# A change to a kernel

A Trainium2 kernel in Tile. Each change is traced through the code before it is run; then its result is given, and at the end why.

## The inputs

From the reference program:

~~~python
D_MODEL = 1024
BATCH = 1
SEQ = 512
DEPTH = 2
N_EVEN = (DEPTH + 1) // 2
N_ODD = DEPTH // 2
M_WIDTH = D_MODEL // 2
M_HEADS = 4
M_HEAD_DIM = M_WIDTH // M_HEADS
M_CONV = 4
QKV_BLOCK = 4
M_CHUNK = 64
S_WIDTH = D_MODEL // 2
S_GROUP = 16
S_GROUPS = S_WIDTH // S_GROUP
S_STATE = 64
DT_MIN = 1e-3
DT_MAX = 1e-1
IN_EVEN = 2 * M_WIDTH + S_WIDTH
MIX_EVEN = M_WIDTH + S_WIDTH
H_EXPAND = 128
H_HEADS = D_MODEL // H_EXPAND
H_WIDTH = H_HEADS * H_EXPAND
H_CHUNK = 64
IN_ODD = 4 * H_WIDTH
D_FF = -(-8 * D_MODEL // (3 * 256)) * 256
EPS = 1e-6
kernel_name = 'hybrid_mlstm_s5_hgrn2_trunk'
~~~

The reference program's inputs, by name, type and shape:

~~~text
x: float32 [1, 512, 1024]
norm_g: float32 [2, 4, 1024]
ab_w_in: float32 [1, 1024, 1536]
ab_conv_w: float32 [1, 4, 512]
ab_conv_b: float32 [1, 512]
ab_wq: float32 [1, 128, 4, 4]
ab_wk: float32 [1, 128, 4, 4]
ab_wv: float32 [1, 128, 4, 4]
ab_w_if: float32 [1, 1536, 8]
ab_b_if: float32 [1, 8]
ab_mh_gain: float32 [1, 512]
ab_skip: float32 [1, 512]
ab_a_re: float32 [1, 32, 64]
ab_a_im: float32 [1, 32, 64]
ab_log_dt: float32 [1, 32]
ab_b_re: float32 [1, 32, 64, 16]
ab_b_im: float32 [1, 32, 64, 16]
ab_c_re: float32 [1, 32, 16, 64]
ab_c_im: float32 [1, 32, 16, 64]
ab_d: float32 [1, 512]
ab_w_glu: float32 [1, 512, 512]
ab_b_glu: float32 [1, 512]
ab_w_out: float32 [1, 1024, 1024]
c_w_in: float32 [1, 1024, 4096]
c_lb_raw: float32 [2, 1024]
c_g_gain: float32 [1, 1024]
c_w_out: float32 [1, 1024, 1024]
ffn_w1: float32 [2, 1024, 2816]
ffn_w3: float32 [2, 1024, 2816]
ffn_w2: float32 [2, 2816, 1024]
~~~

## The kernel

This version passes the check below. Parts that the changes do not touch are left out, as marked.

~~~python
from contextlib import ExitStack
import numpy as np
import concourse.bacc as bacc
import concourse.bass as bass
import concourse.tile as tile
from concourse import mybir
from concourse.bass_utils import run_bass_kernel_spmd
F32 = mybir.dt.float32
F32R = mybir.dt.float32r
BF16 = mybir.dt.bfloat16
AF = mybir.ActivationFunctionType
ALU = mybir.AluOpType
PSUM = bass.MemoryType.PSUM
T = 512
D = 1024
KD = 8
EPS = 1e-6
WARM = 9
# ... lines 19 to 24 stand in the diff
ORDER = "f0 q0 f1 q1 v0 f2 q2 f3 q3 g0 g1 v1 f4 q4 f5 q5 g2 f6 q6 g3 f7 q7 g4 g5 g6 g7".split()
ENDS = (27, 95, 135)
ELSEWHERE = [i + j for i in ENDS for j in range(3)]
BANKS = {"mm": 4, "s": 2, "m": 2}
def table(**k):
    r, o = {}, 0
    for n, w in k.items():
# ... lines 32 to 37 left out
class Sched:
    def __init__(self, nc):
        self.nc = nc
        self.fr = dict(pe=0.0, v=0.0, a=0.0, g=0.0, d=0.0)
# ... lines 42 to 46 left out
        self.alone = False
    def spawn(self, gen, wake=0.0, prio=1):
        self.n += 1
        self.tasks.append([wake, prio, self.n, gen, None, None, 0.0])
    SLACK = 1.8
    def on(self, eng, t=0.0):
        return ["v" if eng == "tt" and self.alone else eng.replace("tt", "g"), t]
    def signal(self, key, t):
        self.ev[key] = t
    def run(self):
        while self.tasks:
            now = self.fr["pe"]
            best = None
            for t in self.tasks:
                if t[4] is not None:
# ... lines 62 to 65 left out
                w = max(t[0], t[6], 0.0 if t[5] is None else self.fr[t[5]] - self.SLACK)
                key = (max(w, now), t[1], w, t[2])
                if best is None or key < best[0]:
                    best = (key, t, w)
            if best is None:
                raise RuntimeError("tasks wait for " + str([t[4] for t in self.tasks]))
            t = best[1]
            self.fr["pe"], self.w = best[0][0], best[2]
            self.cur = t
# ... lines 75 to 94 left out
        self.fr[eng] = s + cost
# ... lines 96 to 103 left out
    def mm(self, out, lhsT, rhs, start=True, stop=True, after=0.0, beside=False):
        p = 4 if lhsT.dtype == F32 else 1
        n = 12 if beside else max(self._n(out), 32 * p)
        self.nc.tensor.matmul(out, lhsT=lhsT, rhs=rhs, start=start, stop=stop, skip_group_check=True)
        return self._go("pe", after, p * n / 2400.0 + 0.003)
    def tp(self, out, in_, ident, after=0.0):
        self.nc.tensor.transpose(out, in_, ident)
        return self._go("pe", after, 0.107)
    def act(self, out, in_, func=AF.Copy, scale=1.0, bias=0.0, after=0.0):
        x = (0 if isinstance(scale, float) else 0.093) + (0 if isinstance(bias, float) else 0.093)
        t = self.SETS.get(func, self.table)
        if t != self.table:
            self.table = t
            self.nc.scalar.preload_act_table_set(t)
            self.fr["a"] = max(self.fr["a"], self.w) + 1.29
        self.nc.scalar.activation(out=out, in_=in_, func=func, scale=scale, bias=bias)
        return self._go("a", after, self._n(out) / 1200.0 + 0.08 + x)
    def tt(self, out, in0, in1, op, after=0.0, eng="v"):
        n = self._n(out)
        if eng == "v" or self.alone and op != ALU.pow:
            self.nc.vector.tensor_tensor(out=out, in0=in0, in1=in1, op=op)
            return self._go("v", after, n / 960.0 + 0.07)
        self.nc.gpsimd.tensor_tensor(out=out, in0=in0, in1=in1, op=op)
        return self._go("g", after, n * (0.00176 if op == ALU.mult and len(in0.shape) > 2 else 0.0022) + (0.2 + 0.17 * n if op == ALU.pow else 0.1))
    def ts(self, out, in0, s1, op0, s2=None, op1=ALU.bypass, after=0.0, eng="v"):
        n = self._n(out)
        e = self.nc.vector if eng == "v" else self.nc.gpsimd
        e.tensor_scalar(out=out, in0=in0, scalar1=s1, scalar2=s2, op0=op0, op1=op1)
        return self._go(eng, after, n / 1530.0 + (0.065 if isinstance(s1, float) else 0.12) if eng == "v" else n * 0.00096 + 0.1)
    def stt(self, out, in0, scalar, in1, op0, op1, after=0.0):
        self.nc.vector.scalar_tensor_tensor(out=out, in0=in0, scalar=scalar, in1=in1, op0=op0, op1=op1)
        return self._go("v", after, self._n(out) / 960.0 + 0.13)
    def scan(self, out, d0, d1, op0, op1, after=0.0):
        self.nc.vector.tensor_tensor_scan(out, d0, d1, 0.0, op0, op1)
        return self._go("v", after, self._n(out) / 480.0 + 0.07)
    def zero(self, out, value=0.0):
        self.nc.gpsimd.memset(out, value)
        return self._go("g", 0.0, self._n(out) * 0.0009 + 0.05)
    def dma(self, out, in_, after=0.0, mb=0.0):
# ... lines 143 to 145 left out
class Weights:
# ... lines 147 to 150 left out
        self.S, self.pool, self.chunks = S, pool, chunks
        self.raw, self.t, self.place = {}, {}, {}
        self.used = 0
        self.bias = 0.5
    def load(self, i, after=0.0):
# ... lines 156 to 159 left out
        r = self.pool.tile([128, 1024], F32, name="wraw", tag="wraw", bufs=self.RB)
        ts = []
# ... lines 162 to 167 left out
    def task(self):
        S = self.S
        ring = []
        for i in range(len(self.chunks)):
# ... lines 172 to 190 left out
            r, n, ts = self.raw.pop(i)
            for j, (c, t) in enumerate(zip(self.pieces(i, n), ts)):
                if t > S.fr["pe"]:
                    yield t
                t1 = S.act(h[:, c], r[:, c], after=t)
# ... lines 196 to 212 left out
class Kernel:
    def __init__(self, ctx, tc, a, out):
        self.ctx, self.tc, self.nc, self.a, self.out = ctx, tc, tc.nc, a, out
        self.S = Sched(tc.nc)
        self.cst = ctx.enter_context(tc.tile_pool(name="cst", bufs=1))
        self.per = ctx.enter_context(tc.tile_pool(name="per", bufs=1))
        self.wp = ctx.enter_context(tc.tile_pool(name="wp", bufs=1))
        self.ps = ctx.enter_context(tc.tile_pool(name="ps", bufs=4, space=PSUM))
        self.nbank = dict.fromkeys(BANKS, 0)
        self.X = self.per.tile([128, KD, 516], F32, name="X")
        self.Y = self.per.tile([128, KD, T], F32, name="Y")
# ... lines 224 to 237 left out
    def alloc(self, tag):
        return (yield from self.allocs(tag, 1))[0]
    def allocs(self, tag, count):
        n0 = self.nbank[tag]
        self.nbank[tag] += count
        r = []
        for n in range(n0, n0 + count):
            if n >= BANKS[tag]:
                yield ("free", tag, n - BANKS[tag])
            r.append((self.ps.tile([128, 512], F32, name=f"b{tag}{n}", tag=tag, bufs=BANKS[tag]), ("free", tag, n)))
# ... lines 248 to 259 left out
    def pt(self, tag, shape=(128, 512), dt=F32, bufs=1):
        return self.per.tile(list(shape), dt, name=tag, tag=tag, bufs=bufs)
    def consts(self):
        S, nc, c = self.S, self.nc, self.cst
# ... lines 264 to 274 left out
        self.tx = [0.0] * KD
        t1 = S.dma(p1, a["p1"], mb=0.1)
        self.t1 = t1
# ... lines 278 to 280 left out
        def late():
# ... lines 282 to 285 left out
            t = S.dma(self.setb.rearrange("p (r x) -> p r x", r=2)[:, :, 0:512],
                      a["s5bc"].rearrange("p (r x) -> p r x", r=2), mb=0.52)
            S.signal("setb", t)
# ... lines 289 to 295 left out
        S.spawn(late(), prio=0)
        S.nc.scalar.preload_act_table_set(S.SETS[AF.Sin])
        S.table = S.SETS[AF.Sin]
        self.mean = c.tile([128, 1], F32, name="mean")
        self.one = c.tile([128, 1], F32, name="one")
        self.mhalf = c.tile([128, 4], F32, name="mhalf")
        z = self.pt("xl7")
        S.zero(z)
        ps = self.ps.tile([128, 512], F32, name="warm", tag="m", bufs=BANKS["m"])
        for _ in range(WARM):
            S.mm(ps, z[:, 0:128].bitcast(F32R), z.bitcast(F32R))
# ... lines 307 to 321 stand in the diff
        t = S.ts(r[:, :nt], ps[:, :nt], EPS, ALU.add, after=t)
        self.free(key)
        t = S.tt(q[:, :nt], r[:, :nt], self.mhalf[:, :nt], ALU.pow, after=t, eng="g")
        return q, t
    def rstd_rows(self, q, nt, tag, strided=False, after=0.0):
        S = self.S
        yield "p2"
        yield after
        ps, key = yield from self.alloc("m")
        for i in range(nt):
            t = S.mm(ps[:, 128 * i:128 * i + 128], q[:, i:i + 1].to_broadcast([128, 128]), self.ident, after=after)
        yield t
        if tag is None:
            return ps[:, :128 * nt], t
        rb = self.pt(tag) if isinstance(tag, str) else tag
        if strided:
            t = S.act(rb.rearrange("p (c s) -> p s c", s=nt), ps[:, :128 * nt].rearrange("p (s c) -> p s c", s=nt),
                      after=t)
        else:
            t = S.act(rb, ps[:, :128 * nt], after=t)
        self.free(key)
        return rb, t
    def prod(self, ps, chunk, xh, xl, ks, cols, first=True, last=True, kofs=0):
        S = self.S
# ... lines 346 to 348 left out
        for j, k in enumerate(ks):
# ... lines 350 to 353 left out
            S.mm(ps, h[:, w, :], xl[k][:, cols], start=False, stop=False)
            t = S.mm(ps, l[:, w, :], xh[k][:, cols], start=False, stop=z)
            yield t
    def full(self, xh, xl, nk, evac, need=None, k0=0):
        S = self.S
        i = self.W.take()
        yield ("w", i)
        ps, key = yield from self.alloc("mm")
        if need is None:
            for t in self.prod(ps, i, xh, xl, range(k0, k0 + nk), slice(0, T), kofs=k0):
                yield 0
        else:
            for k in range(nk):
                yield need[k]
                for t in self.prod(ps, i, xh, xl, [k0 + k], slice(0, T), first=k == 0, last=k == nk - 1, kofs=k0):
                    yield 0
        self.W.release(i)
        S.spawn(self.evac(evac(ps, slice(0, T), t), key), wake=t, prio=1.3)
    def start4(self, evacs, ready):
        S = self.S
# ... lines 374 to 393 left out
    def out_phase(self, xh, xl, nk, src, dst, gi=None, nxt=None, need=None, k0=0):
        S = self.S
# ... lines 396 to 406 left out
        acc, accs = None, []
        self.fin = [None] * KD
        def ev(ps, cols, t, m):
# ... lines 410 to 413 left out
            alone = m >= KD - (2 if nxt is None else 1) if hf else False
# ... lines 415 to 423 left out
            elif not alone:
                sq = self.pt(f"n{2 + m % 2}")
                t = S.act(sq[:, cols], self.y[m][:, cols], AF.Square, after=t)
                t = S.tt(acc[:, cols], acc[:, cols], sq[:, cols], ALU.add, after=t, eng="v" if m >= KD - 2 else "g")
            else:
                sq = self.rj if m == KD - 1 else self.pt("n4")
# ... lines 430 to 452 left out
    def junction(self, accs, cols, gi, nxt):
        S = self.S
# ... lines 455 to 457 left out
        rb, t = yield from self.rstd_rows(q, 2, self.rj[:, cols] if nxt or not hf else None, after=t)
# ... lines 459 to 470 left out
        for k in range(KD + 2):
            yield t
            if k < KD:
                if hf == 0:
                    self.xh[k] = self.pt(f"xh{k}", dt=F32R)
                    self.xl[k] = self.pt(f"xl{k}", dt=F32R)
                tmp = self.jt[k % 4 // 2][:, 256 * (k % 2):256 * (k % 2) + 256]
                tk[k] = S.stt(tmp, self.y[k][:, cols], self.ng[:, l, i, k:k + 1], rb, ALU.mult, ALU.mult, after=t)
            if 0 < k <= KD:
                j = k - 1
                xk = self.x[j][:, cols]
                tmp = self.jt[j % 4 // 2][:, 256 * (j % 2):256 * (j % 2) + 256]
                tk[j] = S.tt(xk, xk, tmp, ALU.add, after=tk[j])
# ... lines 484 to 486 left out
            t = max(t, S.fr["v"] - 0.6)
        S.signal(("half", gi), t)
        if hf == 1:
            S.spawn(self.prenorm(nxt), wake=max(S.fr["g"], S.fr["v"], self.tsq))
    def finish(self, rb, cols, t):
        S = self.S
        for k in range(0, KD, 2):
            tk = []
            for j in (k, k + 1):
                yield t
                xk, tmp = self.x[j][:, cols], self.fin[j][:, cols]
                tk.append((xk, tmp, S.tt(tmp, self.y[j][:, cols], rb, ALU.mult, after=t)))
            for (xk, tmp, t1), eng in zip(tk, "gg" if k == 2 else "gv"):
                t1 = S.tt(xk, xk, tmp, ALU.add, after=t1, eng=eng)
            S.dma(self.out[:, k:k + 2, cols], self.X[:, k:k + 2, cols], after=max(S.fr["g"], t1), mb=0.26)
            t = max(t, S.fr["v"] - 0.6)
    def operand(self, k, cols, nxt, tk):
        S = self.S
        xk = self.x[k][:, cols]
        h, l = self.xh[k][:, cols], self.xl[k][:, cols]
        g = self.ng[:, nxt[0], nxt[1], k:k + 1]
        t1 = S.act(h, xk, scale=g, after=tk)
        if k == 0:
            S.act(self.acc2[:, cols], xk, AF.Square, after=tk)
        else:
            sq = self.pt(f"n{2 + k % 2}")
            self.tsq = S.act(sq[:, cols], xk, AF.Square, after=tk)
            if k < KD - 1 or not cols.start:
                S.tt(self.acc2[:, cols], self.acc2[:, cols], sq[:, cols], ALU.add, after=self.tsq)
        def low():
            t2 = S.stt(l, xk, g, h.bitcast(F32), ALU.mult, ALU.subtract, after=t1)
            if k == KD - 1 and cols.start:
                self.tsq = S.tt(self.acc2[:, cols], self.acc2[:, cols], sq[:, cols], ALU.add, after=self.tsq)
            S.signal((nxt, k, cols.start // 256), t2)
        return low
    def startup(self, nxt):
# ... lines 523 to 529 stand in the diff
            h = self.xh[k] = self.pt(f"xh{k}", dt=F32R)
            l = self.xl[k] = self.pt(f"xl{k}", dt=F32R)
            t = S.act(h, self.x[k], scale=g, after=self.tx[k])
            yield t
            t = S.stt(l, self.x[k], g, h.bitcast(F32), ALU.mult, ALU.subtract, after=t)
            S.signal((nxt, k, 1), t)
            S.spawn(self.square(k, nxt), prio=1.05)
# ... lines 537 to 559 stand in the diff
        self.rb = rb
        S.signal(("rb", nxt), t)
    def ffn(self, l, nxt):
        S = self.S
        me = (l, 2)
        with_pool = self.tc.tile_pool(name=f"ffn{l}", bufs=1)
        fp = with_pool.__enter__()
# ... lines 567 to 570 left out
        def ev1(j):
            def f(ps, cols, t):
                yield ("rb", me)
                a1 = fp.tile([128, T], F32, name="a1", tag="a1", bufs=3)
                t = S.tt(a1, ps, self.rb, ALU.mult, after=t)
# ... lines 576 to 580 left out
        def ev3(j, pos):
            def f(ps, cols, t):
                yield ("rb", me)
                a3 = fp.tile([128, T], F32, name="a3", tag="a3", bufs=2)
                t = S.tt(a3, ps, self.rb, ALU.mult, after=t)
# ... lines 586 to 590 left out
                t1 = S.act(gh[j], a3, after=t)
                yield t1
                t = S.tt(gl[j], a3, gh[j].bitcast(F32), ALU.subtract, after=t1)
# ... lines 594 to 596 left out
        for p, nk in enumerate(PARTS):
# ... lines 598 to 600 left out
            if p == 0:
                yield from self.start4(todo[:4], me)
                todo = todo[4:]
            for e in todo:
                yield from self.full(self.xh, self.xl, KD, e)
# ... lines 606 to 610 left out
        S, c = self.S, self.cst
# ... lines 612 to 627 left out
    def mixer1(self, nxt):
        S = self.S
        me = (1, 0)
        pool = self.tc.tile_pool(name="mix1", bufs=1)
        fp = pool.__enter__()
# ... lines 633 to 672 left out
        def evg(h):
            def f(ps, cols, t):
# ... lines 675 to 689 left out
                t1 = S.act(oh[h], a, after=t)
# ... lines 691 to 700 left out
        def gates():
            for h in range(8):
# ... lines 703 to 712 left out
                t1 = S.act(d, a, AF.Ln, after=t)
# ... lines 714 to 741 left out
        def head(h, em, d, b, dec, t4, t6):
# ... lines 743 to 766 left out
            st = w2("st", 1, (128, 8, 128))
# ... lines 768 to 771 left out
            for c in (0, 1, 3, 5, 2, 4, 6):
                pp = slice(64 * (c % 2), 64 * (c % 2) + 64)
# ... lines 774 to 796 left out
            sq = self.pt("n6")
# ... lines 798 to 820 left out
        S.spawn(gates(), prio=1)
        S.spawn(heads(), prio=1)
        ev = dict(f=evf, q=evq, g=evg)
        for o in ORDER[4:]:
# ... lines 825 to 829 left out
            for j in range(4):
# ... lines 831 to 834 left out
                for kk, t_ in order if j < 3 else sorted(order, key=lambda o: o[1]):
                    k = 2 * j + kk
                    ps, key = bs[t_]
                    c = slice(128 * t_, 128 * t_ + 128)
                    S.mm(ps, self.xh[k][:, c], wh[:, 512 * kk:512 * kk + 512], start=k == 0, stop=False, after=tw)
                    S.mm(ps, self.xh[k][:, c], wl[:, 512 * kk:512 * kk + 512], start=False, stop=False)
                    t = S.mm(ps, self.xl[k][:, c], wh[:, 512 * kk:512 * kk + 512], start=False, stop=k == KD - 1)
                    yield 0
                    if k == KD - 1:
                        S.spawn(self.evac(evv(t_, n)(ps, None, t), key), wake=t)
                self.W.release(i)
        def put():
            yield ("hd", 7)
            for j, tags in enumerate((("v0", "v1"), ("v2", "v3"), ("st", "xw"))):
                self.W.put(ENDS[2] + j, fp, tags, D)
        S.spawn(put())
        yield from self.out_phase(oh, ol, KD, None, None, (1, 1), nxt, need=[("out1", h) for h in range(8)])
        pool.__exit__(None, None, None)
    def angle(self, r, th, k):
        S = self.S
        S.ts(k, th, 1.0 / TWO_PI, ALU.mult, MAGIC, ALU.add)
        S.ts(k, k, MAGIC, ALU.subtract)
        S.stt(r, k, -C1, th, ALU.mult, ALU.add)
        S.stt(r, k, -C2, r, ALU.mult, ALU.add)
        S.stt(r, k, -C3, r, ALU.mult, ALU.add)
    def sincos(self, sn, cs, r, k, outs=None):
        S = self.S
        S.ts(r, r, 6.28, ALU.min, -6.28, ALU.max)
        t = S.act(k, r, AF.Sin, scale=0.5, after=S.fr["v"])
        t = S.act(sn, r, AF.Sin, scale=0.25, after=t)
        yield t
        S.stt(cs, k, -2.0, k, ALU.mult, ALU.mult, after=t)
        S.stt(sn, sn, -2.0, sn, ALU.mult, ALU.mult)
        S.ts(sn, sn, 2.0, ALU.mult, 2.0, ALU.add)
        for so, co, e in outs or [(sn, cs, None)]:
            c = (slice(None),) * 2 + (e,) if outs else slice(None)
            S.ts(co, cs[c], 1.0, ALU.add)
            S.tt(so, sn[c], k[c], ALU.mult)
    def s5_setup(self, fp):
        S, nc = self.S, self.nc
        w = lambda n, sh: fp.tile(list(sh), F32, name=n)
        tmp = [fp.tile([128, 512], F32, name=f"set{i}", tag=f"t{i}") for i in (2, 3, 4)]
        par = self.p1("s5").rearrange("p (i g) -> p i g", i=3)
        bri = self.setb[:, 0:512].rearrange("p (r g e) -> p r g e", r=2, g=16)
# ... lines 879 to 887 stand in the diff
        sm = w("s5sm", (128, 14, 16))
        dt, th, mag, r, k, sn, cs, ar, ai, x1, x2, gr, gi, rho = [sm[:, i, :] for i in range(14)]
        are, aim = par[:, 0], par[:, 1]
        nc.vector.memset(k, float(np.float32(np.e)))
        def exp(o, x):
            t = S.tt(o, k, x, ALU.pow, after=max(td, S.fr["v"]), eng="g")
            S.ts(x2, x, float(1.0 - np.float32(np.e) / np.e), ALU.mult, 1.0, ALU.add)
# ... lines 895 to 913 stand in the diff
        yield from exp(mag, x1)
        yield S.on("v")
        self.angle(r, th, ar)
        yield S.on("v")
        yield from self.sincos(sn, cs, r, k)
        yield S.on("v")
# ... lines 920 to 923 left out
        S.tt(ar, mag, cs, ALU.mult)
        S.tt(ai, mag, sn, ALU.mult)
        yield S.on("v")
        S.ts(x1, ar, -1.0, ALU.add)
        S.tt(gi, ai, are, ALU.mult)
        S.tt(gr, x1, are, ALU.mult)
        S.tt(x1, x1, aim, ALU.mult)
        S.tt(cs, ai, aim, ALU.mult)
        yield S.on("v")
        S.tt(gi, gi, x1, ALU.subtract)
# ... lines 934 to 941 stand in the diff
        S.ts(k, r, 12288.0, ALU.add)
        S.ts(k, k, 12288.0, ALU.subtract)
        S.tt(x1, r, k, ALU.subtract)
        ei = self.sel[:, 32:56].unsqueeze(1).broadcast_to([128, 16, 24])
        b24 = lambda z: z.unsqueeze(2).broadcast_to([128, 16, 24])
        yield S.on("v")
        S.tt(q24, b24(k), ei, ALU.mult)
        S.ts(k24, q24, 1.0 / TWO_PI, ALU.mult, MAGIC, ALU.add)
        yield S.on("v")
        S.ts(k24, k24, MAGIC, ALU.subtract)
        S.stt(r24, k24, -C1, q24, ALU.mult, ALU.add)
        yield S.on("v")
        S.tt(q24, b24(x1), ei, ALU.mult)
        S.stt(r24, k24, -C2, r24, ALU.mult, ALU.add)
# ... lines 956 to 972 stand in the diff
        g1 = gr.unsqueeze(2).broadcast_to([128, 16, 16])
        g2 = gi.unsqueeze(2).broadcast_to([128, 16, 16])
        S.tt(A1, g1, bri[:, 0], ALU.mult)
        S.tt(B1, g2, bri[:, 1], ALU.mult)
        yield S.on("v")
        S.tt(A2, g1, bri[:, 1], ALU.mult)
        S.tt(B2, g2, bri[:, 0], ALU.mult)
        yield S.on("v")
# ... lines 981 to 988 stand in the diff
            p, q = pc[:, :, :, (e - 1) // 2], pc[:, :, :, e // 2]
            S.tt(x1, p[:, 0], q[:, 0], ALU.mult)
            S.tt(x2, p[:, 1], q[:, 1], ALU.mult)
            S.tt(cs, p[:, 0], q[:, 1], ALU.mult)
            yield S.on("v")
            S.tt(dt, p[:, 1], q[:, 0], ALU.mult)
            S.tt(pc[:, 0, :, e], x1, x2, ALU.subtract)
            t = S.tt(pc[:, 1, :, e], cs, dt, ALU.add)
            S.act(pb[:, :, :, 3 - e], pc[:, :, :, e - 1], after=t)
        S.tt(rho, mag, mag, ALU.mult)
# ... lines 999 to 1021 stand in the diff
        kd = self.tts[:, 1024:1536].rearrange("p (g u q) -> p g u q", g=16, u=2)
        ci = [cri[:, 0].rearrange("p g e -> p (g e)"), nci]
        S.ts(nci, cri[:, 1].rearrange("p g e -> p (g e)"), -1.0, ALU.mult)
        self.WB = [[None] * 4, [None] * 4]
        def turn(q, t):
            yield "p2"
            for i in range(2):
                wb = fp.tile([128, 4, 128], F32, name=f"WB{i}{q}", tag=f"S{1 + i}{q}")
                self.WB[i][q] = wb
                ps, key = yield from self.alloc("s")
                for p in range(4):
                    tp = S.tp(ps[:, 128 * p:128 * p + 128], m1[i][q][:, p, :], self.ident, after=t)
                yield tp
                S.act(wb, ps.rearrange("p (g x) -> p g x", x=128), after=tp)
                self.free(key)
            S.signal(("WB", q), S.fr["a"] + 0.2)
            ps, key = yield from self.alloc("s")
            for p in range(4):
                c = slice(64 * q + 32 * (p // 2), 64 * q + 32 * (p // 2) + 32)
                o = ps[32 * p:32 * p + 32, 0:128]
                S.mm(o, ci[0][:, c], m1[0][q][:, p, :], start=True, stop=False, beside=p > 0)
                tp = S.mm(o, ci[1][:, c], m1[1][q][:, p, :], start=False, stop=True, beside=p > 0)
            nonlocal nt
            nt += 1
            if nt == 4:
                S.signal("m1", tp)
            yield tp
# ... lines 1049 to 1075 stand in the diff
            yield ("kk", q)
        ps, key = yield from self.alloc("s")
        for g in range(4):
            c = slice(128 * g, 128 * g + 128)
            t = S.tp(ps[:, c], kk[:, c], self.ident)
        yield t
        k4 = kd.rearrange("p (a b) u q -> p a b u q", b=2)
        for b in range(2):
            src = ps.rearrange("p (a z) -> p a z", z=64)[:, :, 48 * b:48 * b + 16]
            t = S.tt(k4[:, :, b], src.unsqueeze(2).broadcast_to([128, 8, 2, 16]),
                     self.sel[:, 56:58].unsqueeze(1).unsqueeze(3).broadcast_to([128, 8, 2, 16]), ALU.mult, after=t)
# ... lines 1087 to 1089 left out
        q = slice(96, 128)
        S.tt(kx[q], self.ident[q, 96:128].unsqueeze(1).broadcast_to([32, 16, 32]),
             self.p2("dd")[q].unsqueeze(2).broadcast_to([32, 16, 32]), ALU.mult)
        t = S.tt(kf[q], kf[q], kx[q], ALU.add)
        yield "tz"
# ... lines 1095 to 1099 left out
        S.signal("TT", S.fr["a"])
    def s5_main(self, fp):
        S = self.S
# ... lines 1103 to 1106 left out
        for j in range(4):
            u = self.X[:, j, 0:T]
            ps, key = yield from self.alloc("s")
            for p in range(4):
                c = slice(128 * p, 128 * p + 128)
                t = S.tp(ps[:, c], u[:, c], self.ident)
# ... lines 1113 to 1115 left out
        S.signal("ud", S.fr["pe"])
        v3 = lambda x: x.rearrange("p (g c) -> p g c", g=4)
        for j in range(4):
            yield ("WB", j)
            yield ("cs", j)
            t1, t2, t3, t4 = [fp.tile([128, T], F32, name=f"t{i}", tag=f"t{i}") for i in range(1, 5)]
            co, si = self.cs[j]
            pv = yield from self.allocs("s", 2)
            for i in range(2):
                for p in range(4):
                    c = slice(128 * p, 128 * p + 128)
                    t = S.mm(pv[i][0][:, c], self.WB[i][j][:, p, :], U[j][:, c])
# ... lines 1128 to 1130 left out
            S.tt(t1, vr, co, ALU.mult, after=t)
            yield S.on("v")
            S.tt(t4, vr, si, ALU.mult)
            self.free(kr)
            yield S.on("v")
            S.tt(t3, vi, co, ALU.mult)
            yield S.on("v")
            t = S.tt(t2, vi, si, ALU.mult)
# ... lines 1139 to 1142 left out
            tb_ = S.tt(t3, t3, t4, ALU.subtract, after=t, eng="g")
            for z in (xr, xi):
                S.zero(v3(z)[:, :, 0:1])
            yield S.on("v")
            S.tt(t1, t1, t2, ALU.add)
            yield S.on("v")
            rho = lambda p: self.rho[:, 4 * j + p:4 * j + p + 1].broadcast_to([128, 128])
            for p in range(4):
                c = slice(128 * p, 128 * p + 128)
                t = S.scan(t1[:, c], rho(p), t1[:, c], ALU.mult, ALU.add)
            t = S.tt(t4, t1, si, ALU.mult, after=t, eng="g")
            yield S.on("v", tb_)
            for p in range(4):
                c = slice(128 * p, 128 * p + 128)
                S.scan(t3[:, c], rho(p), t3[:, c], ALU.mult, ALU.add, after=tb_)
            S.tt(t2, t3, si, ALU.mult)
            yield S.on("v", t)
            S.tt(t1, t1, co, ALU.mult)
            yield S.on("v")
            S.tt(t3, t3, co, ALU.mult)
            yield S.on("v")
            a = slice(0, 127)
            b = slice(1, 128)
            ti = S.tt(v3(xi)[:, :, b], v3(t4)[:, :, a], v3(t3)[:, :, a], ALU.add)
            yield S.on("v")
            t = S.tt(v3(xr)[:, :, b], v3(t1)[:, :, a], v3(t2)[:, :, a], ALU.subtract)
            S.signal(("cd", j), max(t, ti))
            S.spawn(self.s5_out(fp, j, xr, xi), wake=max(t, ti), prio=1.1)
            yield t
# ... lines 1172 to 1193 stand in the diff
    def s5_out(self, fp, j, xr, xi):
        S = self.S
        U = self.U
        yield "TT"
        yield ("WC", j)
        ps, key = yield from self.alloc("mm")
        for p in range(4):
            c = slice(128 * p, 128 * p + 128)
            S.mm(ps[:, c], U[j][:, c], self.TT[:, 4 * j + p, :], start=True, stop=False)
            S.mm(ps[:, c], xr[:, c], self.WC[0][j][:, p, :], start=False, stop=False)
            t = S.mm(ps[:, c], xi[:, c], self.WC[1][j][:, p, :], start=False, stop=True)
# ... lines 1205 to 1209 left out
        ps, key = yield from self.alloc("mm")
        for i in range(4):
            c = slice(128 * i, 128 * i + 128)
            t = S.tp(ps[:, c], U[j][:, c], self.ident)
# ... lines 1214 to 1221 left out
        t = S.tt(self.yl[j], U[j], self.yh[j].bitcast(F32), ALU.subtract, after=t1_)
        S.signal(("yl", j), t)
    def ml_setup(self, fp):
        S, nc = self.S, self.nc
        wq = self.p2("wqkv").rearrange("p (i j e) -> p i j e", i=3, j=4)
        wt = self.p2("wqkt").rearrange("p (i j e) -> p i j e", i=2, j=4)
        self.cv = self.p2("conv").rearrange("p (j i) -> p j i", j=4)
        self.hv = self.p2("hv").rearrange("p (i j) -> p i j", i=3)
        self.bif = self.p2("bif")
# ... lines 1231 to 1241 stand in the diff
        self.bd = []
        tb = 0.0
        for i, tag in enumerate(("n2", "n3", "n6")):
            b = self.pt(tag)
            self.bd.append(b)
            yield S.on("tt")
            t = S.tt(b.rearrange("p (j n e) -> p j n e", j=4, n=32),
                     (wq if i == 2 else wt)[:, i].unsqueeze(2).broadcast_to([128, 4, 32, 4]),
                     self.sel[:, 0:32].unsqueeze(1).unsqueeze(3).broadcast_to([128, 4, 32, 4]), ALU.mult, eng="g")
            tb = t if i == 1 else tb
        yield S.on("tt")
        t = S.tt(wif, wif, wq.rearrange("p i j e -> p (i j) e").unsqueeze(3).broadcast_to([128, 12, 4, 8]), ALU.mult,
                 eng="g")
        yield S.on("tt")
        S.tt(wif[:, :, 0:2, :], wif[:, :, 0:2, :], wif[:, :, 2:4, :], ALU.add, eng="g")
        t = S.tt(wif[:, :, 0, :], wif[:, :, 0, :], wif[:, :, 1, :], ALU.add, eng="g")
        yield S.on("v", t)
        S.stt(wif[:, 0:4, 0, :], wif[:, 4:8, 0, :], 128.0 ** -0.5, wif[:, 0:4, 0, :], ALU.mult, ALU.add, after=t)
        for z, i in ((0, 0), (1, 8)):
            S.act(self.wg[:, z, :, 0:8], wif[:, i:i + 4, 0, :], after=S.fr["v"])
        S.ts(self.negm, self.tri, 1e30, ALU.mult, -1e30, ALU.add)
        S.act(self.idb, self.ident)
        S.signal("ml", S.fr["a"])
        yield tb
        ps, key = yield from self.alloc("m")
        for j in range(4):
            c = slice(128 * j, 128 * j + 128)
            t = S.mm(ps[:, c], self.bd[0][:, c], self.bd[1][:, c])
        yield S.on("a", t)
        t = S.act(self.bd[0], ps, scale=128.0 ** -0.5, after=t)
        self.free(key)
        S.signal("bd", t)
    def conv(self, j, t):
        S = self.S
        x, y = self.Y[:, j], self.xc[:, j]
        w = lambda i: self.cv[:, j, i:i + 1]
        yield S.on("a", t)
        yield S.act(y, x, AF.Identity, scale=w(3), bias=w(4), after=t)
        for i in (2, 1, 0):
            sh = 3 - i
            yield S.on("v")
            t = S.stt(y[:, sh:], x[:, :T - sh], w(i), y[:, sh:], ALU.mult, ALU.add)
        yield S.on("a", t)
        t = S.act(y, y, AF.Silu, after=t)
        S.signal(("xc", j), t)
    def mlstm(self, fp):
        S, nc = self.S, self.nc
        self.mxh = None
# ... lines 1290 to 1302 stand in the diff
                S.act(qT[j], ps, after=t)
                self.free(key)
            S.signal("qd", t)
        def values():
            yield "ud"
            for j in range(4):
                yield ("xm", j)
            for i in range(4):
                S.zero(v1[i][:, :, 128:129], 1.0)
                ps, key = yield from self.alloc("m")
# ... lines 1313 to 1318 left out
        G = fp.tile([128, T], F32, name="G", tag="e1", bufs=2)
        K2 = fp.tile([128, T], F32, name="K2", tag="e1", bufs=2)
        RR = self.pt("n1")
        for z in (G, RR):
            S.zero(z)
        S.zero(G[32:36], 1.0)
        S.zero(RR[0:4], 1.0)
        S.spawn(values(), prio=0.8)
        S.spawn(queries(), prio=1.15)
# ... lines 1328 to 1330 left out
        pg, kg = yield from self.alloc("mm")
# ... lines 1332 to 1334 left out
        for j in range(4):
            yield ("xc", j)
        for j in range(4):
            t = S.mm(pg[32 * j:32 * j + 32], self.wg[:, 0, j], xc[:, j], start=False, stop=True, beside=j > 0)
# ... lines 1339 to 1343 left out
        pg, kg = yield from self.alloc("m")
        t = S.mm(pg[0:36], self.p2("gsel"), K2, after=t)
        yield S.on("a", t)
        t = S.act(lf, pg[32:36], AF.Identity, bias=self.bif[32:36], after=t)
        t0 = S.act(li, pg[0:4], AF.Identity, bias=self.bif[0:4])
        self.free(kg)
        yield S.on("a", t0)
        S.act(b, lf, AF.Abs, after=t)
# ... lines 1352 to 1354 left out
        S.stt(lf, lf, 0.0, b, ALU.min, ALU.subtract, after=t)
# ... lines 1356 to 1366 left out
        t1 = t
# ... lines 1368 to 1376 left out
        one = lambda h: self.sel[:, 62 + h:63 + h].broadcast_to([128, 128])
# ... lines 1378 to 1398 left out
        S.spawn(head(0), prio=1.2)
        S.spawn(head(1), prio=1.2)
        yield t
        ps, key = yield from self.alloc("m")
# ... lines 1403 to 1464 left out
    def post(self, fp, i, pn, po, gate, t, to):
        S, nc = self.S, self.nc
# ... lines 1467 to 1479 left out
        st = fp.tile([128, 7, 4], F32, name="mst", tag="mst", bufs=4)
# ... lines 1481 to 1506 left out
        ps, key = yield from self.alloc("mm")
# ... lines 1508 to 1530 left out
        t1 = S.act(self.mxh[:, :, tok[i]], o, after=t)
# ... lines 1532 to 1534 left out
    def skip(self):
        S = self.S
        yield "kw"
        for j in range(4):
            yield ("P", j)
            yield S.on("a")
            S.act(self.xc[:, j], self.xc[:, j], scale=self.hv[:, 1, j:j + 1])
        S.signal("sk", S.fr["a"])
    def mixer0(self, nxt):
        S, nc = self.S, self.nc
        me = (0, 0)
        pool = self.tc.tile_pool(name="mix0", bufs=1)
        fp = pool.__enter__()
        self.setb = fp.tile([128, 1536], F32, name="setb")
        self.xc = fp.tile([128, 4, T], F32, name="xc")
        self.tts = fp.tile([128, 2048], F32, name="tts", tag="kT")
        for tag in ("S6", "S6", "tp", "t1", "t2", "t3", "t4", "e1", "e1") + tuple(
                f"S{i}{q}" for i in (1, 2) for q in range(4)):
            fp.tile([128, 2 * T if tag == "S6" else T], F32, name=tag, tag=tag, bufs=2 if tag in ("S6", "e1") else 1)
        self.consts()
        S.spawn(self.startup(me), prio=0)
        S.spawn(self.W.task(), prio=0.5)
        S.spawn(self.s5_setup(fp), prio=1.05)
        S.spawn(self.ml_setup(fp), prio=0.85)
        S.spawn(self.s5_main(fp), prio=1)
        S.spawn(self.mlstm(fp), prio=1.05)
        S.spawn(self.skip(), prio=1.1)
        def evu(s, ps, t):
            yield ("rc", me)
            yield S.on("a")
            for j in range(4):
                u = self.X[:, j, 0:T].rearrange("p (g s e) -> p g s e", g=4, s=4)
                t = S.act(u[:, :, s, :], ps[:, 128 * j:128 * j + 128].rearrange("p (g e) -> p g e", g=4),
                          scale=self.rc[:, s:s + 1], after=t)
# ... lines 1569 to 1571 left out
        for j in range(4):
            i = self.W.take()
            for kk in range(2):
# ... lines 1575 to 1577 left out
                yield (me, k, 1)
                xs = [x[k].rearrange("p (c s) -> p s c", s=4) for x in (self.xh, self.xl)]
                for s in range(4):
                    ps, key = bs[s]
                    S.mm(ps, xs[0][:, s], wh[:, 512 * kk:512 * kk + 512], start=k == 0, stop=False, after=tw)
                    S.mm(ps, xs[0][:, s], wl[:, 512 * kk:512 * kk + 512], start=False, stop=False)
                    t = S.mm(ps, xs[1][:, s], wh[:, 512 * kk:512 * kk + 512], start=False, stop=k == KD - 1)
                    if k == KD - 1:
                        S.spawn(self.evac(evu(s, ps, t), key), wake=t, prio=0.6)
                    yield 0
# ... lines 1588 to 1594 stand in the diff
                S.signal(("xm", j), t)
                S.spawn(self.conv(j, t), wake=t, prio=0.75)
            return f
        def evz(j):
            def f(ps, cols, t):
                yield "vd"
                yield "gx"
                yield ("xc", j)
                yield S.on("v", t)
                t = S.tt(self.Y[:, j], ps, self.rb, ALU.mult, after=t)
                yield "read"
                yield S.on("a", t)
                t = S.act(self.Y[:, j], self.Y[:, j], AF.Silu, after=t)
                S.signal(("zs", j), t)
            return f
        for j in range(4):
            yield from self.full(self.xh, self.xl, KD, evm(j))
            self.W.bias = 3.0
        for j in range(4):
            yield from self.full(self.xh, self.xl, KD, evz(j))
        S.signal("zmd", S.fr["pe"])
        osh, osl = [None] * 4, [None] * 4
        def evo(m):
            def f(ps, cols, t):
# ... lines 1619 to 1621 left out
                t = S.act(sg, ps, AF.Sigmoid, bias=self.hv[:, 2, m:m + 1], after=t)
# ... lines 1623 to 1628 left out
                t1 = S.act(osh[m], sg, after=t)
                yield S.on("v", t1)
                t = S.tt(osl[m], sg, osh[m].bitcast(F32), ALU.subtract, after=t1)
                S.signal(("os", m), t)
            return f
        for g in range(2):
            i = self.W.take()
            yield ("w", i)
            for mm in range(2):
                for k in range(4):
                    yield ("yl", k)
                ps, key = yield from self.alloc("mm")
                for k in range(4):
                    for t in self.prod(ps, i, self.yh, self.yl, [k], slice(0, T), first=k == 0, last=k == 3,
# ... lines 1643 to 1654 left out
        self.W.bias = 0.0
# ... lines 1656 to 1659 left out
        yield from self.out_phase(osh, osl, 4, None, part, need=[("os", k) for k in range(4)])
        for i in range(4):
            yield ("om", i)
        S.spawn(tail(), prio=0)
# ... lines 1664 to 1690 left out
    at = dict(q=0, f=8, g=24)
# ... lines 1692 to 1744 left out
        S = K.S
# ... lines 1746 to 1758 left out
    I = {k: np.asarray(v) for k, v in inputs.items()}
# ... lines 1760 to 1768 left out
~~~

## The check

Each version is built for the chip and then run in the instruction-level simulator with its race detector on. The run must end, and the outputs must be finite and agree with the reference within bounds. A version can fail by a data race, a semaphore race, a deadlock, NaN or inf, wrong values, a read of memory that it has not written, or a refusal by the build. The simulator fills memory that was never written with NaN and refuses most reads of bytes that still belong to an earlier tile. Tile gives a tile its slot at its first write; tiles of one tag take their slots in the order in which the code first writes them, while other ready work may be reordered; a deadlock over slots is found when the kernel is built. The race detector takes semaphore waits and drains, with what follows from them, as order. Queue order serves between TensorE's matmuls and transposes, except in the row-tile case below; on another engine it does not order a compute instruction's write after an earlier compute instruction's read, whatever the distance. It also counts as data races, when nothing orders them, two engines on one PSUM bank and 32-partition quadrant, reads included; two matmuls from different row tiles of one tiling mode into one bank and quadrant; and two Pool instructions in which different Q7 cores both read or both write the same 16 partitions, the cores being counted from each operand's start partition. A wait on an engine's compute instruction covers its earlier compute instructions. Most reads of SBUF or PSUM bytes last written under another tensor's name are refused, padding included.

## Change 1, to the kernel above

~~~diff
--- before.py
+++ after.py
@@ -19,6 +19,7 @@
 PARTS = (6, 8, 8)
 TWO_PI = 6.283185307179586
 MAGIC = 12582912.0
+PI = 3.14159250
 C1 = 6.28125
 C2 = 0.0019350051879882812
 C3 = TWO_PI - C1 - C2
@@ -307,15 +308,18 @@
         S.zero(self.mean, 1.0 / D)
         S.zero(self.one, 1.0)
         S.zero(self.mhalf, -0.5)
-    def rstd_cols(self, accs, nt, strided=False, after=0.0):
+    def rstd_cols(self, accs, nt, after=0.0):
         S = self.S
         yield after
-        ps, key = yield from self.alloc("m")
-        v = [a.rearrange("p (c s) -> p s c" if strided else "p (s c) -> p s c", s=nt) for a in accs]
-        for j in range(len(v)):
-            for i in range(nt):
-                t = S.mm(ps[:, i:i + 1], v[j][:, i, :], self.mean, start=i + j == 0, stop=j == len(v) - 1,
-                         after=after if j == len(v) - 1 else 0.0)
+        if accs is None:
+            (ps, key), t = self.sums, after
+        else:
+            ps, key = yield from self.alloc("m")
+            v = [a.rearrange("p (s c) -> p s c", s=nt) for a in accs]
+            for j in range(len(v)):
+                for i in range(nt):
+                    t = S.mm(ps[:, i:i + 1], v[j][:, i, :], self.mean, start=i + j == 0, stop=j == len(v) - 1,
+                             after=after if j == len(v) - 1 else 0.0)
         yield t
         r = self.pt("rstat", (128, 4), bufs=2)
         q = self.pt("rcol", (128, 4), bufs=3)
@@ -523,7 +527,6 @@
         S = self.S
         self.xh = [None] * KD
         self.xl = [None] * KD
-        self.acc2 = self.pt("n1")
         for k in range(KD):
             yield ("x", k)
             g = self.ng[:, nxt[0], nxt[1], k:k + 1]
@@ -537,23 +540,22 @@
     def square(self, k, nxt):
         S = self.S
         if k == 0:
-            t = S.act(self.acc2, self.x[k], AF.Square)
+            self.sums = yield from self.alloc("m")
         else:
-            if k > 2:
-                yield ("sq", k - 2)
-            sq = self.pt(f"n{2 + k % 2}")
-            t = S.act(sq, self.x[k], AF.Square)
             yield ("sq", k - 1)
-            yield t
-            pool = k < KD - 2 and max(S.fr["g"], S.fr["pe"]) + 1.2 < max(S.fr["v"], S.fr["pe"]) + 0.6
-            t = S.tt(self.acc2, self.acc2, sq, ALU.add, after=t, eng="g" if pool else "v")
+        sq = self.Y[:, k]
+        t = S.act(sq, self.x[k], AF.Square)
+        yield t
+        v = sq.rearrange("p (c s) -> p s c", s=4)
+        for i in range(4):
+            t = S.mm(self.sums[0][:, i:i + 1], v[:, i, :], self.mean, start=i + k == 0, stop=k == KD - 1, after=t)
         S.signal(("sq", k), t)
         if k == KD - 1:
             S.spawn(self.prenorm(nxt), wake=t, prio=0)
     def prenorm(self, nxt):
         S = self.S
         st = nxt == (0, 0)
-        q, t = yield from self.rstd_cols([self.acc2], 4, strided=st, after=S.cur[0])
+        q, t = yield from self.rstd_cols(None if st else [self.acc2], 4, after=S.cur[0])
         self.rc = q
         S.signal(("rc", nxt), t)
         rb, t = yield from self.rstd_rows(q, 4, "n4", strided=st, after=t)
@@ -879,9 +881,9 @@
         cri = self.setb[:, 768:1280].rearrange("p (r g e) -> p r g e", r=2, g=16)
         pb = self.setb[:, 1280:1408].rearrange("p (r g s) -> p r g s", r=2, g=16)
         pc = self.setb[:, 1408:1536].rearrange("p (r g s) -> p r g s", r=2, g=16)
-        m1 = [[self.Y[:, 4 * i + q].rearrange("p (g x) -> p g x", g=4) for q in range(4)] for i in range(2)]
         self.WC = [[fp.tile([128, 4, 128], F32, name=f"WC{i}{q}", tag=f"S{3 + i}{q}") for q in range(4)]
                    for i in range(2)]
+        m1 = self.WC
         self.TT = fp.tile([128, 16, 128], F32, name="TT", tag="S5")
         td = self.t1
         yield td
@@ -895,19 +897,14 @@
             yield t
             S.tt(o, o, x2, ALU.mult, after=t)
         def zeros():
-            for i in range(2):
-                for q in range(4):
+            for q in range(4):
+                for i in range(2):
                     yield S.on("g")
                     S.zero(self.WC[i][q])
+                S.signal(("z", q), S.fr["g"])
             yield S.on("g")
             S.zero(self.TT)
             S.signal("tz", S.fr["g"])
-        def zeros1():
-            for q in range(4):
-                for i in range(2):
-                    yield S.on("g")
-                    S.zero(self.Y[:, 4 * i + q])
-                S.signal(("z", q), S.fr["g"])
         yield from exp(dt, par[:, 2])
         S.tt(x1, are, dt, ALU.mult)
         S.tt(th, aim, dt, ALU.mult)
@@ -934,8 +931,9 @@
         S.tt(gr, gr, cs, ALU.add)
         S.tt(gi, gi, x2, ALU.mult)
         S.tt(gr, gr, x2, ALU.mult)
-        oab = [self.pt("n0"), self.pt("n5")]
-        q24, k24, r24, c24 = [z[:, 0:384].rearrange("p (g e) -> p g e", g=16) for z in tmp + oab[:1]]
+        self.ra = self.tts[:, 1792:1920].rearrange("p (g e) -> p g e", g=16)
+        self.rbb = self.setb[:, 512:768].rearrange("p (g e) -> p g e", g=16)
+        q24, k24, r24 = [z[:, 0:384].rearrange("p (g e) -> p g e", g=16) for z in tmp]
         S.ts(th, r, 4.0, ALU.mult)
         self.angle(r, th, k)
         yield S.on("v")
@@ -956,17 +954,13 @@
         yield S.on("v")
         S.stt(r24, k24, -C3, r24, ALU.mult, ALU.add)
         S.tt(r24, r24, q24, ALU.add)
-        yield "setb"
-        yield S.on("v")
-        self.tba = self.setb[:, 512:768].rearrange("p (z g e) -> p z g e", z=2, g=16)
-        tbb = [z.rearrange("p (z g e) -> p z g e", z=2, g=16) for z in (self.xc[:, 3], self.setb[:, 0:512])]
-        self.tbb = tbb[0]
-        yield from self.sincos(q24, c24, r24, k24, [(z[:, 1], z[:, 0], e) for z, e in
-                                                    ((self.tba, slice(0, 8)), (self.tbb, slice(8, 24)))])
+        yield S.on("v")
+        for z, e in ((self.ra, slice(0, 8)), (self.rbb, slice(8, 24))):
+            S.ts(z, r24[:, :, e], PI, ALU.min, -PI, ALU.max)
         self.cs = {}
         S.spawn(self.rotations(fp), wake=S.fr["v"], prio=1)
-        S.spawn(zeros1(), prio=0.6)
-        S.spawn(zeros(), prio=1)
+        S.spawn(zeros(), prio=0.6)
+        yield "setb"
         yield S.on("v")
         A1, B1, A2, B2 = [tmp[i // 2][:, 256 * (i % 2):256 * (i % 2) + 256].rearrange("p (g e) -> p g e", g=16)
                           for i in range(4)]
@@ -981,8 +975,6 @@
         S.tt(bri[:, 0], A1, B1, ALU.subtract)
         S.tt(bri[:, 1], A2, B2, ALU.add)
         yield S.on("v")
-        nc.vector.memset(pb[:, 0, :, 3], 1.0)
-        nc.vector.memset(pb[:, 1, :, 3], 0.0)
         S.ts(pc[:, 0, :, 0], ar, 0.0, ALU.add)
         S.ts(pc[:, 1, :, 0], ai, 0.0, ALU.add)
         for e in range(1, 4):
@@ -999,23 +991,25 @@
         S.tt(rho, rho, rho, ALU.mult)
         self.rho = rho
         yield max(S.fr["v"], S.fr["a"] + 0.2)
-        def outer(dst, q, p, ip, m, im, op):
-            g = slice(4 * q, 4 * q + 4)
-            pp = lambda i: p[:, i, g].unsqueeze(3).broadcast_to([128, 4, 4, 16])
-            mm = lambda i: m[:, i, g].unsqueeze(2).broadcast_to([128, 4, 4, 16])
+        oab = [self.pt("n0"), self.pt("n5")] + [fp.tile([128, 512], F32, name=f"set{i}", tag=f"t{i}") for i in (1, 2)]
+        def outer(w, z, ns, p, ip, m, im, op):
+            g = slice(8 * z, 8 * z + 8)
+            pp = lambda i: p[:, i, g, 0:ns].unsqueeze(3).broadcast_to([128, 8, ns, 16])
+            mm = lambda i: m[:, i, g].unsqueeze(2).broadcast_to([128, 8, ns, 16])
             nonlocal no
-            A4, B4 = [z[:, 256 * (no % 2):256 * (no % 2) + 256].rearrange("p (g s e) -> p g s e", g=4, s=4) for z in oab]
-            no += 1
-            pool = not S.alone and S.fr["g"] < max(S.fr["v"], S.fr["pe"]) + 0.3
-            t = S.tt(B4, pp(ip[1]), mm(im[1]), ALU.mult, eng="g" if pool else "v")
+            A4, B4 = [o[:, 0:128 * ns].rearrange("p (g s e) -> p g s e", g=8, s=ns) for o in oab[2 * no:2 * no + 2]]
+            no = 1 - no
+            S.tt(B4, pp(ip[1]), mm(im[1]), ALU.mult)
+            yield S.on("v")
             S.tt(A4, pp(ip[0]), mm(im[0]), ALU.mult)
-            yield S.on("v", t if pool else 0.0)
-            d = dst.rearrange("p g (s u e) -> p g s u e", s=4, u=2)
-            t = S.tt(A4, A4, B4, op, after=t)
-            yield S.on("a", t)
-            for u in range(2):
-                h = slice(64 * u, 64 * u + 64)
-                t = S.act(d[h, :, :, u, :], A4[h], after=t)
+            yield S.on("v")
+            t = S.tt(A4, A4, B4, op)
+            for y in range(2):
+                d = w[2 * z + y].rearrange("p g (s u e) -> p g s u e", s=4, u=2)
+                yield S.on("a", t)
+                for u in range(2):
+                    h = slice(64 * u, 64 * u + 64)
+                    t = S.act(d[h, :, 0:ns, u, :], A4[h, 4 * y:4 * y + 4], after=t)
             return t
         no = nt = 0
         kk, kx, nci = self.tts[:, 0:512], self.tts[:, 512:1024], self.tts[:, 512:768]
@@ -1049,27 +1043,31 @@
             t = S.act(kk[:, 128 * q:128 * q + 128], ps[:, 0:128], after=tp)
             self.free(key)
             S.signal(("kk", q), t)
-        for q in range(4):
-            yield ("z", q)
-            yield from outer(m1[0][q], q, pb, (0, 1), bri, (0, 1), ALU.subtract)
-            t = yield from outer(m1[1][q], q, pb, (0, 1), bri, (1, 0), ALU.add)
-            if q == 3:
-                S.act(tbb[1], tbb[0], after=t)
-                self.tbb = tbb[1]
-            S.spawn(turn(q, t), wake=t, prio=2)
+        for z in range(2):
+            yield ("z", 2 * z + 1)
+            for i in range(2):
+                for q in (2 * z, 2 * z + 1):
+                    d = m1[i][q].rearrange("p g (s u e) -> p g s u e", s=4, u=2)
+                    for u in range(2):
+                        h = slice(64 * u, 64 * u + 64)
+                        S.act(d[h, :, 3, u, :], bri[h, i, 4 * q:4 * q + 4])
+            yield from outer(m1[0], z, 3, pb, (0, 1), bri, (0, 1), ALU.subtract)
+            t = yield from outer(m1[1], z, 3, pb, (0, 1), bri, (1, 0), ALU.add)
+            for q in (2 * z, 2 * z + 1):
+                S.spawn(turn(q, t), wake=t, prio=2)
             yield S.on("v")
         yield "m1"
         S.cur[1] = 0.95
         S.spawn(self.toeplitz(kk, kx, kd), prio=0.9)
-        yield "tz"
-        for q in range(4):
+        for z in range(2):
             yield S.on("v")
-            yield from outer(self.WC[0][q], q, pc, (0, 1), cri, (0, 1), ALU.subtract)
+            yield from outer(self.WC[0], z, 4, pc, (0, 1), cri, (0, 1), ALU.subtract)
         S.ts(pc, pc, -1.0, ALU.mult)
-        for q in range(4):
+        for z in range(2):
             yield S.on("v")
-            t = yield from outer(self.WC[1][q], q, pc, (0, 1), cri, (1, 0), ALU.add)
-            S.signal(("WC", q), t)
+            t = yield from outer(self.WC[1], z, 4, pc, (0, 1), cri, (1, 0), ALU.add)
+            for q in (2 * z, 2 * z + 1):
+                S.signal(("WC", q), t)
     def toeplitz(self, kk, kx, kd):
         S = self.S
         for q in range(4):
@@ -1172,22 +1170,25 @@
     def rotations(self, fp):
         S = self.S
         v4 = lambda x: x.rearrange("p (g a b) -> p g a b", g=4, a=8)
+        yield ("rc", (0, 0))
         for j in range(4):
-            if j > 1:
-                yield ("cd", j - 2)
-            cs = fp.tile([128, 2, T], F32, name="csq", tag="S6", bufs=2)
-            t1 = fp.tile([128, T], F32, name="tp", tag="tp")
+            cs = fp.tile([128, 2, T], F32, name="csq", tag="S6", bufs=2) if j < 2 else self.Y[:, 2 * j:2 * j + 2]
+            k = fp.tile([128, T], F32, name="tp", tag="tp")
             co, si = cs[:, 0], cs[:, 1]
             g4 = slice(4 * j, 4 * j + 4)
-            A = lambda z: self.tba[:, z, g4].unsqueeze(3).broadcast_to([128, 4, 8, 16])
-            B = lambda z: self.tbb[:, z, g4].unsqueeze(2).broadcast_to([128, 4, 8, 16])
-            for o, m, p, q in ((si, ALU.add, 1, 0), (co, ALU.subtract, 0, 1)):
-                yield S.on("tt")
-                S.tt(v4(o), A(0), B(p), ALU.mult, eng="g")
-                yield S.on("tt")
-                S.tt(v4(t1), A(1), B(q), ALU.mult, eng="g")
-                yield S.on("tt")
-                t = S.tt(o, o, t1, m, eng="g")
+            yield S.on("v")
+            t = S.tt(v4(si), self.ra[:, g4].unsqueeze(3).broadcast_to([128, 4, 8, 16]),
+                     self.rbb[:, g4].unsqueeze(2).broadcast_to([128, 4, 8, 16]), ALU.add)
+            yield S.on("a", t)
+            S.act(k, si, AF.Sin, scale=-0.5, after=t)
+            t = S.act(co, si, AF.Sin, scale=0.25, after=t)
+            yield S.on("a", t)
+            t = S.act(si, co, AF.Square, scale=2.0)
+            S.act(co, k, AF.Square)
+            yield S.on("v", t)
+            t = S.stt(si, si, 2.0, k, ALU.subtract, ALU.mult, after=t)
+            yield S.on("a")
+            t = max(t, S.act(co, co, AF.Identity, scale=-2.0, bias=self.one))
             self.cs[j] = co, si
             S.signal(("cs", j), t)
             yield t
@@ -1231,11 +1232,10 @@
         self.wg = self.tts[:, 1536:1792].rearrange("p (z j g) -> p z j g", z=2, j=4)
         self.negm = fp.tile([128, 128], BF16, name="negm")
         self.idb = fp.tile([128, 128], BF16, name="idb")
-        yield ("rb", (0, 0))
+        yield ("rc", (0, 0))
         wif = self.pt("n1")[:, 0:384]
         t = S.dma(wif, self.a["wif"], mb=0.2)
         wif = wif.rearrange("p (j e o) -> p j e o", j=12, e=4)
-        yield ("WB", 0)
         yield "p2"
         yield t
         S.zero(self.wg)
@@ -1290,13 +1290,15 @@
         yield "ml"
         xc = self.xc
         xm = [self.Y[:, j] for j in range(4)]
-        qT = [self.Y[:, 4 + j] for j in range(4)]
+        qT = []
         tok = [slice(128 * i, 128 * i + 128) for i in range(4)]
         v1 = [self.X[:, i, :].rearrange("p (h e) -> p h e", h=4) for i in range(4)]
         def queries():
             yield "bd"
+            yield "zmd"
             for j in range(4):
                 yield ("xc", j)
+                qT.append(self.pt(f"xl{j}"))
                 ps, key = yield from self.alloc("m")
                 t = S.mm(ps, self.bd[0][:, tok[j]], xc[:, j])
                 yield S.on("a", t)
@@ -1588,7 +1590,7 @@
             self.W.release(i)
         def evm(j):
             def f(ps, cols, t):
-                yield "m1"
+                yield ("rb", me)
                 yield S.on("v", t)
                 t = S.tt(self.Y[:, j], ps, self.rb, ALU.mult, after=t)
                 yield "read"
~~~

### Trace

1. Hunks in order.
 - `PI = 3.14159250` is added.
 - `rstd_cols` loses `strided`, and with `accs is None` it uses `self.sums`.
 - `startup` drops `self.acc2 = self.pt("n1")`. `square` writes `self.Y[:, k]` and accumulates 4 PSUM columns in one "m" bank.
 - `m1 = self.WC`, and `zeros1` is merged into `zeros`.
 - `ra` is `tts[:, 1792:1920]`, `rbb` is `setb[:, 512:768]`, `c24` goes, and the angles are clamped to ±PI.
 - The `pb[..., 3]` memsets go.
 - `oab` becomes four tiles: tags n0, n5, t1, t2. `outer` handles eight groups.
 - The m1 and WC loops run over z, and `yield "tz"` goes.
 - `rotations` takes Sin of summed angles; j = 2, 3 live in `Y[:, 4:8]`.
 - `ml_setup` waits on rc and no longer on `("WB", 0)`.
 - `qT` moves to tags xl0 to xl3 after "zmd". `evm` waits on rb.

2. Squares. At k = 0, `self.sums = yield from self.alloc("m")`; k = 1..7 wait on `("sq", k - 1)`, so `sums` exists before use. `start=i + k == 0` is true once, at k = 0, i = 0. The Trainium skill (PSUM page) says this clears the bits of the whole bank on the written quadrants; later first writes to columns 1..3 then overwrite, and k = 1..7 add. Does another group open in that bank? `sums` keeps its tile until `self.free(key)` in `rstd_cols`. `v` is [128, 4, 128], so each lhsT is [128, 128] with `mean` [128, 1]. The sum of squares over D is the same. Closed.

3. `acc2`. `operand` still reads `self.acc2`, and its assignment for later layers is not printed. `RR = self.pt("n1")` and `wif = self.pt("n1")` retake that tag before the first junction, so a startup tile could not have served there. The assignment must sit in the unprinted junction lines. Closed on that.

4. Y ownership. Squares write all eight slices, and PE reads them before "rc". `rotations` opens with `yield ("rc", (0, 0))`, and `evm` waits on rb, which follows rc. j = 2 takes 4:6 and j = 3 takes 6:8, while evm and evz use 0..3. `qT` has left 4..7. Closed.

5. Slices. `setb` viewed as r = 2 by 768 has its DMA fill 0:512 and 768:1280, so 512:768 is free; 16 × 16 = 256 fits. `tts`: kk 0:512, kx 512:1024, kd 1024:1536, wg 1536:1792, ra 1792:1920 (16 × 8). All disjoint. `bri` is read only after `yield "setb"`. Closed.

6. Trigonometry. With s = ra + rbb: k = -sin(s/2); co = sin(s/4); si = 4 sin²(s/4) = 2 - 2cos(s/2); then (si - 2)·k = 2 sin(s/2) cos(s/2) = sin s. co = 1 - 2 sin²(s/2) = cos s. `self.one` is set in `consts`. The identities hold, and |s/2| ≤ PI.

7. Does the clamp alter angles? `r24` is a reduced angle plus `x1 * ei`, where x1 is the remainder of rounding at 12288, at most 2^-11. If ei reaches 112 (128 columns as 8 × 16), the tail reaches 0.055, so a few r24 lie past π. The old limit was 6.28. A rough count is 0.2 % of entries, off by about 0.01 rad. The effect on outputs is small and the bound is not printed, so this is a possible fault only.

8. m1 values. `pb` indices 2, 1, 0 come from e = 1, 2, 3. s = 3 is copied from `bri[h, i, 4q:4q+4]`, shape [64, 4, 16], equal to a product by (1, 0). `outer` with ns = 3 uses 384 of 512 columns, with ns = 4 all 512. `A4[h, 4y:4y+4]` is [64, 4, ns, 16] and matches `d[h, :, 0:ns, u, :]`. m1 and WC share one non-zero pattern, so a single zeroing serves both. `("z", 2z+1)` covers q = 2z and 2z + 1. Values hold.

9. New WAR: the WC outers overwrite m1, which `turn` reads on PE. The trace waits on `"m1"`, signalled at nt == 4, and Tile adds the engine waits. So WC[0][2], [0][3] and the like can be written only after turns 2 and 3 have run on PE.

10. Slots t1 and t2. `oab` adds `fp.tile(..., name=f"set{i}", tag=f"t{i}") for i in (1, 2)`, bufs = 1. `no` alternates 0, 1: m1 z0 uses pairs 0, 1; m1 z1 uses 0, 1; WC[0] uses 0, 1; WC[1] uses 0, 1. Pair 1 (set1, set2) is therefore used up to the last call, `outer(self.WC[1], 1, ...)`, after all four turns. These tiles release only after that call.

11. Who else takes t1? `s5_main` at j = 0: `t1, t2, t3, t4 = [fp.tile(... tag=f"t{i}")]`, first written by `S.tt(t1, vr, co, ...)`. Its printed waits are `("WB", 0)` and `("cs", 0)`, neither tied to "m1" or "WC". Could set1 be finished by then? `("WB", 0)` is signalled by turn 0 right after its two transpose groups, before turn 0's own third bank. Turns 2 and 3 are spawned only after the z = 1 outers. So set1 has accesses to come.

12. Is the trace order then s5_main first? `s5_main` has prio 1, `turn` prio 2, and the key picks the smaller among tasks due. WB 0 comes before turns 2 and 3 have allocated their banks, so s5_main j = 0 should go ahead of them provided U and cs 0 are ready. cs 0 needs only rc and the early angles. U comes from the first in-projection, ahead of the projection whose `evm` formerly waited on "m1". Both are probably ready, though exact times hang on unprinted lines.

13. Does reordering rescue it? The write of t1 waits for set1's release, hence for the last WC outer. If other ready vector work may go ahead, vector order alone is not fatal. But `pv = yield from self.allocs("s", 2)` takes both "s" banks, and they are read by `S.tt(t1, vr, co)` and `S.tt(t4, vr, si)`, and by `S.tt(t3, vi, co)` and `S.tt(t2, vi, si)`. Turns 2 and 3 each need `self.alloc("s")`, written later in the same tag, so they wait for pv's release. The chain: t1 write → set1 release → WC outers with z = 1 → m1 reads of turns 2 and 3 → an "s" bank → pv release → t1 write. This is a cycle, which the builder finds. In the printed old code `oab` was n0 and n5, outside `s5_main`, so no such chain stood there.

14. Remaining places. `queries` now waits on "zmd" while holding no bank; evz evacuations need "vd", "gx" and xc; the signals of "vd" and "gx" are unprinted, but no printed line waits on "qd". `qT` in xl0..3 follows all evz reads of xl by "zmd"; some other users of those tags are unprinted. Dropping `("WB", 0)` in `ml_setup` removes only a delay in the printed lines: n2 and n3 are no longer used by `square`. Dropping "tz" before WC is covered by `("z", q)`.

15. Weighing. The slot cycle through t1 and the two "s" banks comes first, at build, if s5_main j = 0 is traced before the last turn, which the priorities favour. The clamp in step 7 is a weaker, later risk. The forecast is a deadlock found by the build.

Verdict before the run: it deadlocks (chance of passing: 36 in 100).

### Result

The version deadlocked.

~~~text
DeadlockException: Deadlock detected!
Tile wraw_1032 (needed by I-1033, InstDMACopy from kernel.py::144) is waiting for a slot of tag 'wraw' (without tag= or offset=, a tile's tag is its name) of pool 'wp' (bufs=2); all of that tag's slots are held by wraw_768, wraw_852.
Tile t1_810 (needed by I-891, InstTensorTensor from kernel.py::125) is waiting for a slot of tag 't1' (without tag= or offset=, a tile's tag is its name) of pool 'mix0' (bufs=1); all of that tag's slots are held by set1_476.
Tile xr1_1121 (needed by I-1173, InstMemset from kernel.py::141) is waiting for a slot of tag 'S11' of pool 'mix0' (bufs=1); all of that tag's slots are held by WB01_733.
Tile bs14_914 (needed by I-915, InstMatmult from kernel.py::111) is waiting for a slot of tag 's' of pool 'ps' (bufs=2); all of that tag's slots are held by bs12_871, bs13_872.
If the tiles on a line above must be live at the same time, raise bufs= for their tag or give some of them another tag.
  line 1767, in kernel: with tile.TileContext(nc) as tc:
~~~

## Trying a fix

Steps 10 to 13 found it: set1_476 holds tag t1 against t1_810 at I-891, while bs12_871 and bs13_872 likely hold both s banks against a turn's bs14_914. Scratch must leave t1 and t2; n0 and n5 suffice, since Tile orders their reuse.

~~~diff
--- before.py
+++ after.py
@@ -992,12 +992,10 @@
         self.rho = rho
         yield max(S.fr["v"], S.fr["a"] + 0.2)
-        oab = [self.pt("n0"), self.pt("n5")] + [fp.tile([128, 512], F32, name=f"set{i}", tag=f"t{i}") for i in (1, 2)]
+        oab = [self.pt("n0"), self.pt("n5")]
         def outer(w, z, ns, p, ip, m, im, op):
             g = slice(8 * z, 8 * z + 8)
             pp = lambda i: p[:, i, g, 0:ns].unsqueeze(3).broadcast_to([128, 8, ns, 16])
             mm = lambda i: m[:, i, g].unsqueeze(2).broadcast_to([128, 8, ns, 16])
-            nonlocal no
-            A4, B4 = [o[:, 0:128 * ns].rearrange("p (g s e) -> p g s e", g=8, s=ns) for o in oab[2 * no:2 * no + 2]]
-            no = 1 - no
+            A4, B4 = [o[:, 0:128 * ns].rearrange("p (g s e) -> p g s e", g=8, s=ns) for o in oab]
             S.tt(B4, pp(ip[1]), mm(im[1]), ALU.mult)
             yield S.on("v")
@@ -1012,5 +1010,5 @@
                     t = S.act(d[h, :, 0:ns, u, :], A4[h, 4 * y:4 * y + 4], after=t)
             return t
-        no = nt = 0
+        nt = 0
         kk, kx, nci = self.tts[:, 0:512], self.tts[:, 512:1024], self.tts[:, 512:768]
         kd = self.tts[:, 1024:1536].rearrange("p (g u q) -> p g u q", g=16, u=2)
~~~

s5_main can take t1 and t2 once the early setup scratch is done, so its reads free both s banks and the later turns proceed. No tile is added. The next product now waits for the ScalarE copies out of A4, a chain without a bank or slot in it. Left over are the clamp at PI, which may shift a few angles visibly, and a possible hidden slot cycle through n0, n5 or unprinted tasks. Chance of passing: 66 in 100.

The patched version passed the check.

The run confirms that taking `oab` off t1 and t2 cures the fault for the check; the patched version was not run on a chip. The message itself says that bs12_871 and bs13_872 hold both "s" banks. That they are the `pv` of `s5_main`, and that bs14_914 is a turn's, is read from the numbering and from code with lines left out. Given up is the alternation of scratch pairs. The forecast's "a chain without a bank or slot in it" is false: the WC copies out of A4 wait for turns' reads, which need "s" banks. Raising `bufs` for t1 and t2, which the message suggests, was not tried.

## Why change 1 failed

The deciding rule is from the message: a tile waits while its tag's slots are all held, and `t1` has one. A slot is free only after the last use of the tile in it, so scratch kept up to the last `outer` makes the first write of t1 in `s5_main` wait for that call. Before the change, `oab` was taken from n0 and n5, tags that the printed lines of `s5_main` do not take.

On a chip. The build stops while the instructions are being ordered, so no program exists and nothing reaches a chip.

The trace in hindsight. The cause was reached. Steps 10 to 13 decided it and hold in their main line.

Step 12's "before turns 2 and 3 have allocated their banks" likely holds. Bank bs12 implies twelve earlier "s" banks; two for the first in-projection, four for U and six for turns 0 and 1 make twelve, so turns 2 and 3 had likely taken none. The circle holds with their first banks.

The clamp of step 7 stands in the patched version, so it stays within the check's bounds; the run measured neither "0.2 %" nor 0.01 rad. Recounted, 112 × 2^-11 is 0.055.

Step 3 (`acc2`), step 12's timing and step 14's unprinted signals rest on left-out lines or guesses; the pass settles step 3 and step 14 for the simulator.

To carry over. When scratch moves to a tag whose slots another task also needs, find the scratch's last access and ask whether anything it waits for needs a bank or slot which that other task already holds while waiting for the tag.
